# A change to a kernel

A Trainium2 kernel in Tile for eight cores. Each change is traced through the code before it is run; then its result is given, and at the end why.

## The inputs

From the reference program:

~~~python
D_MODEL = 1024
BATCH = 1
SEQ = 2048
DEPTH = 1
GLA_HEADS = 4
GLA_DK = 64
GLA_DV = 128
GLA_QK_WIDTH = GLA_HEADS * GLA_DK
GLA_WIDTH = GLA_HEADS * GLA_DV
GATE_RANK = 16
GATE_NORMALIZER = 16.0
CHUNK = 64
CONV_WIDTH = D_MODEL // 2
CONV_GROUPS = 8
CONV_K = 3
MIX_WIDTH = GLA_WIDTH + CONV_WIDTH
D_FF = int(math.ceil(8 * D_MODEL / 3 / 256) * 256)
NORM_EPS = 1e-6
COL_Q = GLA_QK_WIDTH
COL_K = GLA_QK_WIDTH
COL_V = GLA_WIDTH
COL_G = GLA_WIDTH
COL_A = GATE_RANK
COL_CB = CONV_WIDTH
COL_CC = CONV_WIDTH
COL_CH = CONV_WIDTH
IN_COLS = COL_Q + COL_K + COL_V + COL_G + COL_A + COL_CB + COL_CC + COL_CH
kernel_name = "hymba_gla_shortconv_block"
_drawn_inputs = setup_float32
def setup_float32(seed: int = 0) -> dict:
    key = jax.random.key(0)
    ks = jax.random.split(key, 16)
    f32 = jnp.float32
    n = lambda k, shape, scale: (jax.random.normal(k, shape, f32) * scale)
    return {
        "x": n(ks[0], (BATCH, SEQ, D_MODEL), 1.0),
        "norm1_g": 1.0 + n(ks[1], (DEPTH, D_MODEL), 0.02),
        "w_in": n(ks[2], (DEPTH, D_MODEL, IN_COLS), D_MODEL ** -0.5),
        "w_gate_up": n(ks[3], (DEPTH, GATE_RANK, GLA_QK_WIDTH), GATE_RANK ** -0.5),
        "b_gate": n(ks[4], (DEPTH, GLA_QK_WIDTH), 0.01),
        "gla_norm_g": 1.0 + n(ks[5], (DEPTH, GLA_DV), 0.02),
        "conv_w": n(ks[6], (DEPTH, CONV_K, CONV_WIDTH), CONV_K ** -0.5),
        "w_out": n(ks[7], (DEPTH, MIX_WIDTH, D_MODEL), MIX_WIDTH ** -0.5),
        "norm2_g": 1.0 + n(ks[8], (DEPTH, D_MODEL), 0.02),
        "w_ffn_gate": n(ks[9], (DEPTH, D_MODEL, D_FF), D_MODEL ** -0.5),
        "w_ffn_up": n(ks[10], (DEPTH, D_MODEL, D_FF), D_MODEL ** -0.5),
        "w_ffn_down": n(ks[11], (DEPTH, D_FF, D_MODEL), D_FF ** -0.5),
        "norm_f_g": 1.0 + n(ks[12], (D_MODEL,), 0.02),
    }
def setup_float32(seed=0):
    import zlib
    import numpy as np
    out = dict(_drawn_inputs(seed))
    spreads = {}
    factors = {'b_gate': 8.0, 'gla_norm_g': 6.834, 'norm2_g': 4.98, 'norm_f_g': 2.887}
    for name, (base, spread) in spreads.items():
        noise = np.random.default_rng([zlib.crc32(name.encode()), seed]).standard_normal(out[name].shape)
        drawn = base * np.exp(spread * noise) if base else spread * noise
        out[name] = __import__('jax').numpy.asarray(drawn.astype(out[name].dtype))
    for name, factor in factors.items():
        out[name] = (out[name] * factor).astype(out[name].dtype)
    return out
def setup_inputs():
    return {k: jnp.asarray(v).astype(jnp.bfloat16) for k, v in setup_float32(0).items()}
~~~

## The kernel

This version passes the check below.

~~~python
import numpy as np
import concourse.bass as bass
from concourse import mybir
from concourse.libnrt import PhysicalAddress
from concourse.replica_groups import get_dma_mask_from_physical, logical_to_physical_core_id
BF = mybir.dt.bfloat16
F32 = mybir.dt.float32
ACT = mybir.ActivationFunctionType
ALU = mybir.AluOpType
ENG = mybir.EngineType
D = 1024
FF = 2816
NB = FF // 128
EPS = 1e-6
CQ, CK, CV, CG, CA, CB, CC, CH = 0, 256, 512, 1024, 1536, 1552, 2064, 2576
GROUPS = [list(range(8))]
def input_shard_spec():
    return {}
def kernel(tc, ins, outs):
    with tc.sbuf_pool(name="P", bufs=1) as P, tc.sbuf_pool(name="F", bufs=1) as F, tc.sbuf_pool(
        name="W", bufs=1
    ) as W, tc.psum_pool(name="acc", bufs=4) as PA, tc.psum_pool(name="tp", bufs=2) as PT, tc.psum_pool(
        name="oo", bufs=1
    ) as PO, tc.manual_schedule(engines={ENG.PE, ENG.DVE, ENG.Activation, ENG.Pool, ENG.SP}):
        build(tc, ins, outs, P, F, W, PA, PT, PO)
def build(tc, ins, outs, P, F, W, PA, PT, PO):
    nc = tc.nc
    V, S, G, PE = nc.vector, nc.scalar, nc.gpsimd, nc.tensor
    out = outs[0]
    x = ins["x"]
    w_in, w_out = ins["w_in"][0], ins["w_out"][0]
    w_g, w_u, w_d = ins["w_ffn_gate"][0], ins["w_ffn_up"][0], ins["w_ffn_down"][0]
    SYNC = mybir.DependencyInfo(mybir.DependencyClass.Sync, mybir.DependencyReason.DATA)
    tab = np.zeros((8, 128, 17), np.float32)
    for r in range(8):
        tab[r, :, 0:8] = (np.arange(8) < r).astype(np.float32)
        tab[r, :, 8:16] = np.where(np.arange(8) < r, 0.0, -1e30)
        tab[r, :, 16] = float(r > 0)
    table = nc.inline_tensor(tab, name="rank_table")
    xs = [P.tile([128, D], BF, name=f"x{t}") for t in range(2)]
    xh = F.tile([2, D], BF, name="xh", offset=6144)
    rk = P.tile([128, 17], F32, name="rk")
    off = 0
    def wt(shape, name, dt=BF, at=None):
        nonlocal off
        n = int(np.prod(shape[1:])) * mybir.dt.size(dt)
        o = off if at is None else at
        t = W.tile(shape, dt, name=name, offset=o)
        if at is None:
            off += (n + 63) // 64 * 64
        return t
    held_behind = []
    def load(t, in_, eng=nc.sync):
        d = eng.dma_start(out=t, in_=in_)
        for b in held_behind:
            tc.add_manual_dep(d.ins, b.ins.name, SYNC, reason="exchange_first")
    wi = w_in.rearrange("(o p) c -> p o c", p=128)
    win = {}
    for name, c0, n in [
        ("A", CA, 16), ("K", CK, 256), ("V", CV, 512), ("Q", CQ, 256),
        ("CH", CH, 512), ("CC", CC, 512), ("CB", CB, 512), ("G", CG, 512),
    ]:
        win[name] = (wt([128, 8, n], f"w{name}"), wi[:, :, c0 : c0 + n])
    def load_rows(name, lo, hi, eng=nc.sync):
        o = slice(lo, hi)
        load(win[name][0][:, o, :], win[name][1][:, o, :], eng)
    rows1 = P.tile([8, 128], BF, name="rows1")
    G.dma_start(out=rows1[:], in_=ins["norm1_g"][0].rearrange("(o p) -> o p", p=128))
    load_rows("K", 0, 2, S)
    for arm in tc.SwitchCoreId([ENG.SP]):
        r = arm.logical % 8
        for t, lo, hi in ((0, 0, 512), (0, 512, 1024), (1, 0, 1024)):
            nc.sync.dma_start(
                out=xs[t][:, lo:hi], in_=x[0, r * 256 + t * 128 : r * 256 + t * 128 + 128, lo:hi]
            )
        load_rows("K", 2, 5)
        load_rows("K", 5, 8)
        hoff = (r * 256 + 2046) % 2048
        nc.sync.dma_start(out=xh[:], in_=x[0, hoff : hoff + 2, :])
        nc.sync.dma_start(out=rk[:], in_=table[r, :, :])
    load(win["A"][0][:], win["A"][1])
    for lo, hi in ((0, 2), (2, 5), (5, 8)):
        load_rows("V", lo, hi)
    for name in ("Q", "CH", "CC"):
        load(win[name][0][:], win[name][1])
    wA, wK, wV, wQ, wCH, wCC, wCB, wG = (win[n][0] for n in ("A", "K", "V", "Q", "CH", "CC", "CB", "G"))
    rows = P.tile([23, 128], BF, name="rows")
    wup = P.tile([16, 256], BF, name="wup")
    gf = P.tile([128, D], BF, name="gf")
    ident = P.tile([128, 128], BF, name="ident")
    cmf = P.tile([128, 128], F32, name="cmf", tag="oj")
    causal = P.tile([128, 128], mybir.dt.uint16, name="causal")
    warm = P.tile([128, 128], BF, name="warm")
    one = P.tile([128, 1], F32, name="one")
    rst = P.tile([128, 2, 8], F32, name="rst")
    qz = P.tile([128, 2, 2, 256], BF, name="qz")
    pT = [P.tile([128, 4, 128], BF, name=f"pT{c}") for c in range(2)]
    V.memset(warm[:], 0.0)
    V.memset(ident[:], 0.0)
    V.memset(cmf[:], 1.0)
    V.memset(one[:], 1.0)
    oneb = P.tile([128, 1], BF, name="oneb")
    G.memset(oneb[:], 1.0)
    mhalf = P.tile([128, 4], F32, name="mhalf")
    V.memset(mhalf[:], -0.5)
    V.memset(rst[:], 1.0)
    V.memset(rst[:, 1, 0:1], 0.0)
    for t in range(2):
        V.memset(qz[:, t], 0.0)
    for c in range(2):
        V.memset(pT[c][:], 0.0)
    G.affine_select(
        out=ident[:], in_=ident[:], pattern=[[-1, 128]], compare_op=ALU.not_equal, fill=1.0, base=0, channel_multiplier=1
    )
    G.dma_start(out=rows[8:10, :], in_=ins["b_gate"][0].rearrange("(o p) -> o p", p=128))
    G.dma_start(out=wup[:], in_=ins["w_gate_up"][0])
    G.dma_start(out=rows[0:8, :], in_=ins["norm2_g"][0].rearrange("(o p) -> o p", p=128))
    G.dma_start(out=rows[10:22, :], in_=ins["conv_w"][0].rearrange("j (o p) -> (j o) p", p=128))
    G.dma_start(out=rows[22:23, :], in_=ins["gla_norm_g"][:, :])
    tiny = P.tile([128, 3], F32, name="tiny")
    S.activation(tiny[:, 0:1], warm[:, 0:1], ACT.Softplus)
    wp = PA.tile([128, 128], F32, name="acc")
    for _ in range(21):
        PE.matmul(wp[:], warm[:], warm[:], start=True, stop=True)
    njunk = [0]
    def junk_():
        njunk[0] += 1
        return P.tile([128, D], BF, name=f"junk{njunk[0]}", tag="junk")
    def rstd(r, ss, extra=EPS, ps0=0):
        n, w = ss.shape[0], ss.shape[-1]
        if extra:
            G.tensor_scalar(r, ss, extra, None, ALU.add)
            ss = r
        G.tensor_tensor(r, ss, mhalf[ps0 : ps0 + n, 0:w], ALU.pow)
    def sq_acc(src, acc, n, ps=128, ds_=slice(0, D)):
        S.activation(junk_()[0:ps, ds_], src, ACT.Square, scale=float(n) ** -0.5, accum_out=acc)
    hps = []
    def evac(dst, c0, pa, pb, g):
        cols = slice(c0, c0 + 128)
        V.tensor_tensor(dst[:, 0:5, cols], pa[:], g[:, 0:5].unsqueeze(2).to_broadcast([128, 5, 128]), ALU.mult)
        for o in range(5, 8):
            S.activation(dst[:, o, cols], pb[:, o - 5, :], ACT.Copy, scale=g[:, o : o + 1])
    def evac8(dst, src, g, c0, n, lo, nd, hi):
        if nd > lo:
            V.tensor_tensor(
                dst[:, lo:nd, c0 : c0 + n],
                src[:, lo:nd, 0:n],
                g[:, lo:nd].unsqueeze(2).to_broadcast([128, nd - lo, n]),
                ALU.mult,
            )
        for o in range(nd, hi):
            S.activation(dst[:, o, c0 : c0 + n], src[:, o, 0:n], ACT.Copy, scale=g[:, o : o + 1])
    hT = P.tile([128, 8, 258], BF, name="hT", tag="hT")
    ssn = P.tile([128, 5], F32, name="ssn")
    msn = P.tile([128, 3], F32, name="msn")
    rsn = P.tile([128, 2], F32, name="rsn")
    rso = P.tile([128, 2], F32, name="rso")
    r2 = P.tile([128, 3], F32, name="r2")
    r2b = P.tile([128, 3, 2], BF, name="r2b")
    g1 = P.tile([128, 8], F32, name="g1")
    HF = D // 2
    dj = [P.tile([128, D], BF, name=f"sqs_{t}", tag=f"h{t}") for t in range(2)]
    def ssq_a(t):
        sq_acc(xs[t][:, 0:HF], ssn[:, 2 * t : 2 * t + 1], D, 128, slice(0, HF))
    def ssq_b(t):
        V.tensor_tensor_reduce(
            dj[t][:, 0:HF], xs[t][:, HF:D], xs[t][:, HF:D], 1.0 / D, EPS, ALU.mult, ALU.add, ssn[:, 2 * t + 1 : 2 * t + 2]
        )
    for t in range(2):
        hp3 = [
            PA.tile([128, 3, 128], BF, name="acc"),
            PA.tile([128, 2, 128], BF, name="acc"),
            PT.tile([128, 3, 128], BF, name="tp"),
        ]
        for o in range(8):
            if t == 0 and o == 4:
                g1p = PT.tile([128, 8], BF, name="tp")
                PE.transpose(g1p[:], rows1[:], ident[0:8, 0:8])
            i, k = (0, o) if o < 3 else (1, o - 3) if o < 5 else (2, o - 5)
            PE.transpose(hp3[i][:, k, :], xs[t][:, o * 128 : (o + 1) * 128], ident[:])
        hps.append(hp3)
    ssq_a(0)
    ssq_b(0)
    V.tensor_copy(g1[:], g1p[:])
    for t in range(2):
        c0 = 2 + t * 128
        for i, lo, n in ((1, 3, 2), (2, 5, 3)):
            V.tensor_tensor(
                hT[:, lo : lo + n, c0 : c0 + 128],
                hps[t][i][:],
                g1[:, lo : lo + n].unsqueeze(2).to_broadcast([128, n, 128]),
                ALU.mult,
            )
        for o in range(3):
            S.activation(hT[:, o, c0 : c0 + 128], hps[t][0][:, o, :], ACT.Copy, scale=g1[:, o : o + 1])
    ssq_a(1)
    ssq_b(1)
    sst = ssn[:, 0:4].rearrange("p (t h) -> p h t", t=2)
    G.tensor_tensor(msn[:, 0:2], sst[:, 0, :], sst[:, 1, :], ALU.add)
    rstd(rsn[:], msn[:, 0:2], 0.0)
    sq_acc(xh[:], ssn[0:2, 4:5], D, 2)
    G.affine_select(
        out=cmf[:], in_=cmf[:], pattern=[[1, 128]], compare_op=ALU.is_ge, fill=0.0, base=0, channel_multiplier=-1
    )
    G.dma_start(out=gf[:], in_=ins["norm_f_g"][:].partition_broadcast(128))
    def mm_T(dst, w, c0, m, lo=2, hi=258):
        for o in range(8):
            PE.matmul(dst, w[:, o, c0 : c0 + m], hT[:, o, lo:hi], start=(o == 0), stop=(o == 7))
    def mm_tok(dst, w, t):
        for o in range(8):
            PE.matmul(dst, hT[:, o, 2 + t * 128 : 130 + t * 128], w[:, o, :], start=(o == 0), stop=(o == 7))
    kp = PA.tile([128, 2, 256], F32, name="acc")
    ap_ = PA.tile([128, 2, 16], F32, name="acc")
    atok = P.tile([128, 2, 16], BF, name="atok")
    def half(dst, w, c0, m, t):
        cols = slice(t * 128, (t + 1) * 128)
        mm_T(dst[:, cols], w, c0, m, 2 + t * 128, 130 + t * 128)
    def a_mm(t):
        mm_tok(ap_[:, t, :], wA, t)
    v = P.tile([128, 2, 512], BF, name="v")
    vps = []
    def value_mm(t, lo, hi):
        if lo == 0:
            vps.append(PA.tile([128, 512], F32, name="acc"))
        for o in range(lo, hi):
            PE.matmul(
                vps[t][:], hT[:, o, 2 + t * 128 : 130 + t * 128], wV[:, o, :], start=(o == 0), stop=(o == 7)
            )
    half(kp[:, 0, :], wK, 0, 128, 0)
    half(kp[:, 1, :], wK, 128, 128, 0)
    a_mm(0)
    half(kp[:, 0, :], wK, 0, 128, 1)
    half(kp[:, 1, :], wK, 128, 128, 1)
    a_mm(1)
    svp = PT.tile([128, 23], BF, name="tp")
    PE.transpose(svp[:], rows[:], ident[0:23, 0:23])
    hph = PT.tile([128, 8, 2], BF, name="tp")
    for o in range(8):
        PE.transpose(hph[:, o, :], xh[:, o * 128 : (o + 1) * 128], ident[0:2, 0:2])
    sv = P.tile([128, 23], F32, name="sv")
    V.tensor_copy(sv[:], svp[:])
    g2, gg = sv[:, 0:8], sv[:, 22:23]
    nbg = P.tile([128, 2], F32, name="nbg")
    V.tensor_scalar(nbg[:], sv[:, 8:10], -1.0, None, ALU.mult)
    evac8(hT, hph, g1, 0, 2, 0, 8, 8)
    V.tensor_tensor(atok[:], ap_[:], rsn[:].unsqueeze(2).to_broadcast([128, 2, 16]), ALU.mult)
    value_mm(0, 0, 2)
    atp = PT.tile([16, 2, 128], BF, name="tp")
    for t in range(2):
        PE.transpose(atp[:, t, :], atok[:, t, :], ident[:])
    aT = P.tile([16, 256], BF, name="aT")
    V.tensor_copy(aT[:].rearrange("p (t n) -> p t n", t=2), atp[:])
    value_mm(1, 0, 2)
    zp = PA.tile([128, 2, 256], F32, name="acc")
    for p in range(2):
        PE.matmul(zp[:, p, :], wup[:, p * 128 : (p + 1) * 128], aT[:], start=True, stop=True)
    value_mm(0, 2, 5)
    value_mm(1, 2, 5)
    value_mm(0, 5, 8)
    V.reciprocal(r2[:, 0:2], msn[:, 0:2])
    G.tensor_scalar(msn[0:2, 2:3], ssn[0:2, 4:5], EPS, None, ALU.add)
    G.tensor_scalar(rso[:], rsn[:], 128.0**-0.5, None, ALU.mult)
    value_mm(1, 5, 8)
    L = F.tile([128, 2, 256], F32, name="L", offset=0)
    B = F.tile([128, 2, 256], F32, name="B", offset=2048)
    Bc = F.tile([128, 2, 256], F32, name="Bc", offset=4096)
    E1 = F.tile([128, 2, 256], F32, name="E1", offset=6144)
    E2 = F.tile([128, 2, 256], F32, name="E2", offset=8192)
    for p in range(2):
        S.activation(L[:, p, :], zp[:, p, :], ACT.Softplus, bias=nbg[:, p : p + 1], scale=-1.0)
    S.activation(tiny[:, 1:2], L[:, 1, 0:1], ACT.Exp, scale=-1.0)
    snd = P.tile([128, 260], BF, name="snd")
    for p in range(2):
        V.tensor_tensor_scan(
            B[:, p, :], one[:].to_broadcast([128, 256]), L[:, p, :], 0.0, ALU.mult, ALU.add
        )
    for p in range(2):
        for c in range(2):
            s = slice(c * 128, (c + 1) * 128)
            (V if p else G).tensor_scalar(
                Bc[:, p, s], B[:, p, s], B[:, p, c * 128 + 63 : c * 128 + 64], None, ALU.subtract
            )
    V.reciprocal(r2[0:2, 2:3], msn[0:2, 2:3])
    V.tensor_copy(r2b[:, 0:2, 0], r2[:, 0:2])
    V.tensor_tensor(r2[0:2, 2:3], r2[0:2, 2:3], rk[0:2, 16:17], ALU.mult)
    V.tensor_tensor(r2b[:, 0:2, 1], r2[:, 0:2], r2b[:, 0:2, 0], ALU.subtract)
    kT = P.tile([128, 2, 256], BF, name="kT")
    for p in range(2):
        S.activation(E2[:, p, :], Bc[:, p, :], ACT.Exp, scale=1.0 / 16)
    for t in range(2):
        S.activation(v[:, t, :], vps[t][:], ACT.Copy, scale=r2[:, t : t + 1])
    V.tensor_copy(r2b[0:2, 2, 0:1], r2[0:2, 2:3])
    V.tensor_tensor(r2b[0:2, 2, 1:2], r2[0:2, 2:3], r2b[0:2, 2, 0:1], ALU.subtract)
    for p in range(2):
        V.tensor_tensor(kT[:, p, :], kp[:, p, :], E2[:, p, :], ALU.mult)
    df = P.tile([128, 4, 2], F32, name="df")
    ex = P.tile([128, 4, 2], F32, name="ex")
    et = P.tile([128, 2, 2], F32, name="et")
    V.tensor_copy(df[:, 0, :], Bc[:, :, 127])
    V.tensor_copy(df[:, 1, :], Bc[:, :, 255])
    V.tensor_copy(df[:, 2, :], B[:, :, 63])
    V.tensor_tensor(df[:, 3, :], B[:, :, 191], B[:, :, 127], ALU.subtract)
    V.tensor_copy(snd[:, 256:258], B[:, :, 255])
    V.tensor_tensor(snd[:, 258:260], B[:, :, 255], snd[:, 256:258], ALU.subtract)
    qp = PA.tile([128, 2, 256], F32, name="acc")
    mm_T(qp[:, 0, :], wQ, 0, 128)
    ktok = P.tile([128, 2, 2, 128], BF, name="ktok")
    ktp = [PT.tile([128, 2, 128], BF, name="tp") for c in range(2)]
    for p in range(2):
        for c in range(2):
            PE.transpose(ktp[c][:, p, :], kT[:, p, c * 128 : (c + 1) * 128], ident[:])
    S.copy(ktok[:, 0, :, :], ktp[0][:])
    V.tensor_copy(ktok[:, 1, :, :], ktp[1][:])
    S.activation(ex[:], df[:], ACT.Exp, scale=-1.0 / 16)
    V.tensor_tensor(et[:, 0, :], ex[:, 0, :], ex[:, 2, :], ALU.mult)
    V.tensor_tensor(et[:, 1, :], ex[:, 1, :], ex[:, 3, :], ALU.mult)
    V.tensor_copy(causal[:], cmf[:])
    chs, us = [], []
    def conv_h(ct):
        hp_ = PA.tile([128, 258], F32, name="acc")
        mm_T(hp_[:], wCH, ct * 128, 128, 0, 258)
        t = P.tile([128, 258], BF, name=f"chs{ct}")
        S.copy(t[:], hp_[:])
        chs.append(t)
    def conv_r(ct):
        G.tensor_tensor(chs[ct][:], chs[ct][:], R2[:], ALU.mult)
    rp = PA.tile([128, 258], F32, name="acc")
    for c0, n, t in ((0, 2, 2), (2, 128, 0), (130, 128, 1)):
        for i in range(2):
            PE.matmul(
                rp[:, c0 : c0 + n],
                r2b[0:n, t, i : i + 1].to_broadcast([n, 128]),
                ident[0:n, 0:n],
                start=(i == 0),
                stop=(i == 1),
            )
    KV = P.tile([128, 2, 2, 128], F32, name="KV")
    for c in range(2):
        tp_ = PA.tile([128, 2, 256], F32, name="acc")
        for p in range(2):
            PE.matmul(tp_[:, p, :], ktok[:, c, p, :], v[:, c, p * 256 : (p + 1) * 256], start=True, stop=True)
        for hh in range(2):
            s = slice(hh * 64, hh * 64 + 64)
            src = tp_[s, :, hh * 128 : hh * 128 + 128]
            if c == 0:
                for p in range(2):
                    S.activation(KV[s, c, p, :], src[:, p, :], ACT.Copy, scale=ex[s, c, p : p + 1])
            else:
                V.tensor_tensor(
                    KV[s, c, :, :], src, ex[s, c, :].unsqueeze(2).to_broadcast([64, 2, 128]), ALU.mult
                )
    S.activation(E1[:], Bc[:], ACT.Exp, scale=-1.0 / 16)
    R2 = P.tile([128, 258], F32, name="R2")
    mm_T(qp[:, 1, :], wQ, 128, 128)
    conv_h(0)
    for p in range(2):
        V.scalar_tensor_tensor(
            snd[:, p * 128 : (p + 1) * 128], KV[:, 0, p, :], et[:, 1, p : p + 1], KV[:, 1, p, :], ALU.mult, ALU.add
        )
    V.tensor_copy(R2[:], rp[:])
    rcv = P.tile([128, 8, 260], BF, name="rcv")
    with tc.collective(replica_groups=GROUPS, shared_outs=[rcv[:]], sems=1) as cc:
        (rs,) = cc.sems
        inc = cc.remote_dma_broadcast_einops(rcv[:], snd[:], remote_sem=rs, repeat="R p f -> S p R f")
        cc.wait_inc(rs, inc, acquire=[rcv[:]])
        held_behind.append(cc.last_trigger)
    for name in ("CB", "G"):
        for hf in range(2):
            load_rows(name, 4 * hf, 4 * hf + 4)
    wO = wt([128, 8, D], "wO")
    wo_v = w_out.rearrange("(o p) c -> p o c", p=128)
    for o in range(0, 8, 2):
        load(wO[:, o : o + 2, :], wo_v[:, o : o + 2, :])
    FC = [(0, 512), (512, 512), (1024, 512), (1536, 512), (2048, 512), (2560, 256)]
    wg_v = w_g.rearrange("(o p) c -> p o c", p=128)
    wu_v = w_u.rearrange("(o p) c -> p o c", p=128)
    g_start = off
    wGs, wUs = [], []
    def load_gu(i, at=None):
        c0, n = FC[i]
        a = wt([128, 8, n], f"wg{i}", at=at)
        load(a[:], wg_v[:, :, c0 : c0 + n])
        b = wt([128, 8, n], f"wu{i}", at=None if at is None else at + n * 16)
        load(b[:], wu_v[:, :, c0 : c0 + n])
        wGs.append(a)
        wUs.append(b)
    for i in range(4):
        load_gu(i)
    held_behind.clear()
    mT = P.tile([128, 8, 256], BF, name="mT")
    ys = {}
    def conv_c(ct):
        cp_ = PA.tile([128, 258], F32, name="acc")
        mm_T(cp_[:], wCC, ct * 128, 128, 0, 258)
        u = P.tile([128, 258], BF, name=f"u{ct}")
        V.tensor_tensor(u[:], cp_[:], chs[ct][:], ALU.mult)
        us.append(u)
    def cw(j, ct):
        return sv[:, 10 + j * 4 + ct : 11 + j * 4 + ct]
    def tap0(ct):
        ys[ct] = P.tile([128, 256], F32, name=f"yy{ct}", tag=f"yy{ct % 3}")
        S.activation(ys[ct][:], us[ct][:, 0:256], ACT.Copy, scale=cw(0, ct))
    yb = {}
    def tap1(ct):
        V.scalar_tensor_tensor(ys[ct][:], us[ct][:, 1:257], cw(1, ct), ys[ct][:], ALU.mult, ALU.add)
    def tap2(ct):
        yb[ct] = P.tile([128, 256], BF, name=f"y{ct}")
        V.scalar_tensor_tensor(yb[ct][:], us[ct][:, 2:258], cw(2, ct), ys[ct][:], ALU.mult, ALU.add)
    def conv_b(ct):
        bp_ = PA.tile([128, 256], F32, name="acc")
        mm_T(bp_[:], wCB, ct * 128, 128)
        V.tensor_tensor(mT[:, 4 + ct, :], bp_[:], yb[ct][:], ALU.mult)
    for p in range(2):
        for hh in range(2):
            s = slice(hh * 64, hh * 64 + 64)
            V.scalar_tensor_tensor(qz[s, p, hh, :], qp[s, p, :], 0.125, E1[s, p, :], ALU.mult, ALU.mult)
    conv_r(0)
    for ct in range(1, 3):
        conv_h(ct)
        conv_r(ct)
    tb = P.tile([128, 2, 8], F32, name="tb")
    cs = P.tile([128, 2, 8], F32, name="cs")
    wj = P.tile([128, 2, 8], F32, name="wj")
    ST = P.tile([128, 2, 128], F32, name="ST")
    Sc = P.tile([128, 2, 2, 128], BF, name="Sc")
    S1 = P.tile([128, 2, 128], F32, name="S1")
    wS = F.tile([128, 7, 128], F32, name="wS", offset=0)
    def prefix():
        V.tensor_tensor(
            tb[:],
            rcv[:, :, 256:258].rearrange("p j c -> p c j"),
            rcv[:, :, 258:260].rearrange("p j c -> p c j"),
            ALU.add,
        )
        V.tensor_tensor(tb[:], tb[:], rk[:, 0:8].unsqueeze(1).to_broadcast([128, 2, 8]), ALU.mult)
        V.tensor_tensor_scan(
            cs[:].rearrange("p a b -> p (a b)"),
            rst[:].rearrange("p a b -> p (a b)"),
            tb[:].rearrange("p a b -> p (a b)"),
            0.0,
            ALU.mult,
            ALU.add,
        )
        for p in range(2):
            V.scalar_tensor_tensor(tb[:, p, :], cs[:, p, :], cs[:, p, 7:8], rk[:, 8:16], ALU.subtract, ALU.add)
        S.activation(wj[:], tb[:], ACT.Exp, scale=1.0 / 16)
        S.activation(tiny[:, 2:3], wj[:, 0, 0:1], ACT.Silu)
        G.tensor_tensor(wS[:], rcv[:, 0:7, 128:256], wj[:, 1, 0:7].unsqueeze(2).to_broadcast([128, 7, 128]), ALU.mult)
        G.tensor_tensor(wS[:, 0:3, :], wS[:, 0:3, :], wS[:, 3:6, :], ALU.add)
        G.tensor_tensor(wS[:, 0, :], wS[:, 0, :], wS[:, 1, :], ALU.add)
        G.tensor_tensor(wS[:, 2, :], wS[:, 2, :], wS[:, 6, :], ALU.add)
        G.tensor_tensor(ST[:, 1, :], wS[:, 0, :], wS[:, 2, :], ALU.add)
    def cpred(c, sp):
        V.copy_predicated(
            pT[c][:], causal[:].unsqueeze(1).to_broadcast([128, 4, 128]), sp[:].rearrange("p a b c -> p (a b) c")
        )
    sps = []
    op = [PO.tile([128, 512], F32, name=f"o{c}") for c in range(2)]
    for c in range(2):
        s = slice(c * 128, (c + 1) * 128)
        sp = PA.tile([128, 2, 2, 128], F32, name="acc")
        for p in range(2):
            PE.matmul(sp[:, p, :, :], kT[:, p, s], qz[:, p, :, s], start=True, stop=True)
        sps.append(sp)
    prefix()
    conv_h(3)
    conv_r(3)
    for c in range(2):
        cpred(c, sps[c])
    conv_c(0)
    tap0(0)
    def st0(j):
        if j == 0:
            V.tensor_scalar(ST[:, 0, :], rcv[:, 0, 0:128], wj[:, 0, 0:1], None, ALU.mult)
        else:
            V.scalar_tensor_tensor(
                ST[:, 0, :], rcv[:, j, 0:128], wj[:, 0, j : j + 1], ST[:, 0, :], ALU.mult, ALU.add
            )
    def sc(p, i):
        if i == 0:
            V.scalar_tensor_tensor(S1[:, p, :], ST[:, p, :], et[:, 0, p : p + 1], KV[:, 0, p, :], ALU.mult, ALU.add)
        elif i == 1:
            V.tensor_scalar(Sc[:, 0, p, :], ST[:, p, :], ex[:, 2, p : p + 1], None, ALU.mult)
        else:
            V.tensor_scalar(Sc[:, 1, p, :], S1[:, p, :], ex[:, 3, p : p + 1], None, ALU.mult)
    for j in range(4):
        st0(j)
    conv_c(1)
    tap0(1)
    st0(4)
    tap1(0)
    st0(5)
    tap2(0)
    st0(6)
    for c in range(2):
        for hd in range(4):
            PE.matmul(
                op[c][:, hd * 128 : (hd + 1) * 128],
                pT[c][:, hd, :],
                v[:, c, hd * 128 : (hd + 1) * 128],
                start=(hd == 0),
                stop=False,
                skip_group_check=True,
            )
    conv_c(2)
    tap0(2)
    for p in range(2):
        sc(p, 0)
    for p in range(2):
        sc(p, 1)
    tap1(1)
    for p in range(2):
        sc(p, 2)
    conv_c(3)
    tap0(3)
    tap2(1)
    ss4 = P.tile([128, 2, 4], F32, name="ss4")
    r4 = P.tile([128, 2, 4], F32, name="r4")
    def inter(t):
        s = slice(t * 128, (t + 1) * 128)
        for hd in range(4):
            PE.matmul(
                op[t][:, hd * 128 : (hd + 1) * 128],
                qz[:, hd // 2, hd % 2, s],
                Sc[:, t, hd // 2, :],
                start=False,
                stop=(hd == 3),
                skip_group_check=True,
            )
        oj = P.tile([128, 128], F32, name=f"oj{t}", tag="oj")
        for hd in range(4):
            S.activation(
                oj[:],
                op[t][:, hd * 128 : (hd + 1) * 128],
                ACT.Square,
                scale=rso[:, t : t + 1],
                accum_out=ss4[:, t, hd : hd + 1],
            )
        rstd(r4[:, t, :], ss4[:, t, :])
    sg = P.tile([128, 2, 512], BF, name="sg")
    def gate(t):
        gp = PA.tile([128, 512], F32, name="acc")
        mm_tok(gp[:], wG, t)
        S.activation(sg[:, t, :], gp[:], ACT.Silu, scale=rsn[:, t : t + 1])
    def onorm(t):
        on = P.tile([128, 512], BF, name=f"on{t}")
        for hd in range(4):
            hs = slice(hd * 128, (hd + 1) * 128)
            V.scalar_tensor_tensor(on[:, hs], op[t][:, hs], r4[:, t, hd : hd + 1], sg[:, t, hs], ALU.mult, ALU.mult)
        return on
    def o_to_T(t, on):
        otp = PT.tile([128, 4, 128], BF, name="tp")
        for hd in range(4):
            PE.transpose(otp[:, hd, :], on[:, hd * 128 : (hd + 1) * 128], ident[:])
        V.tensor_scalar(mT[:, 0:4, t * 128 : (t + 1) * 128], otp[:], gg, None, ALU.mult)
    conv_b(0)
    tap1(2)
    tap2(2)
    conv_b(1)
    inter(0)
    tap1(3)
    tap2(3)
    inter(1)
    gate(0)
    conv_b(2)
    on0 = onorm(0)
    gate(1)
    o_to_T(0, on0)
    on1 = onorm(1)
    conv_b(3)
    x1 = [P.tile([128, D], F32, name=f"x1_{t}") for t in range(2)]
    h2T = P.tile([128, 8, 256], BF, name="h2T", tag="hT")
    ss2 = P.tile([128, 2, 4], F32, name="ss2")
    rs2 = P.tile([128, 2], F32, name="rs2")
    h2 = {}
    def proj(t, n, mid=None, defer=False):
        s = slice(t * 128, (t + 1) * 128)
        mp = PA.tile([128, 512], F32, name="acc")
        for o in range(8):
            PE.matmul(mp[:], mT[:, o, s], wO[:, o, n * 512 : (n + 1) * 512], start=(o == 0), stop=(o == 7))
            if o == 3 and mid:
                mid()
        for q, (lo, hi) in enumerate([(0, 512)] if n == 0 else [(0, 256), (256, 512)]):
            ds_ = slice(n * 512 + lo, n * 512 + hi)
            V.scalar_tensor_tensor(
                x1[t][:, ds_], mp[:, lo:hi], rsn[:, t : t + 1], xs[t][:, ds_], ALU.mult, ALU.add
            )
            if not defer:
                sq_acc(x1[t][:, ds_], ss2[:, t, n + q : n + q + 1], D, 128, ds_)
        if n == 0 and not defer:
            proj_eps(t)
    def proj_eps(t):
        G.tensor_scalar(ss2[:, t, 3:4], ss2[:, t, 0:1], EPS, None, ALU.add)
    def norm2_a(t):
        G.tensor_tensor(ss2[:, t, 3:4], ss2[:, t, 3:4], ss2[:, t, 1:2], ALU.add)
        G.tensor_tensor(ss2[:, t, 3:4], ss2[:, t, 3:4], ss2[:, t, 2:3], ALU.add)
        rstd(rs2[:, t : t + 1], ss2[:, t, 3:4], 0.0)
        hh = P.tile([128, D], BF, name=f"h2_{t}", tag=f"h{t}")
        V.tensor_scalar(hh[:, 0:640], x1[t][:, 0:640], rs2[:, t : t + 1], None, ALU.mult)
        S.activation(hh[:, 640:1024], x1[t][:, 640:1024], ACT.Copy, scale=rs2[:, t : t + 1])
        h2[t] = hh
    def norm2_b(t):
        pa = PT.tile([128, 5, 128], BF, name="tp")
        pb = PT.tile([128, 3, 128], BF, name="tp")
        for o in range(8):
            PE.transpose(pa[:, o, :] if o < 5 else pb[:, o - 5, :], h2[t][:, o * 128 : (o + 1) * 128], ident[:])
        evac(h2T, t * 128, pa, pb, g2)
    fT = F.tile([128, NB, 256], BF, name="fT", offset=0)
    nu = [0]
    def unit(f, t0, n):
        ci, c0 = f // 4, (f % 4) * 128
        gu = PA.tile([128, 2, n], F32, name="acc")
        for k, w in enumerate((wGs[ci], wUs[ci])):
            for o in range(8):
                PE.matmul(
                    gu[:, k, :], w[:, o, c0 : c0 + 128], h2T[:, o, t0 : t0 + n], start=(o == 0), stop=(o == 7)
                )
        sgt = P.tile([128, n], BF, name=f"sgt{nu[0]}", tag=f"sgt{nu[0] % 3}")
        nu[0] += 1
        S.activation(sgt[:], gu[:, 0, :], ACT.Silu)
        V.tensor_tensor(fT[:, f, t0 : t0 + n], gu[:, 1, :], sgt[:], ALU.mult)
    proj(0, 0)
    o_to_T(1, on1)
    proj(0, 1)
    norm2_a(0)
    proj(1, 0, defer=True)
    def mid1():
        norm2_b(0)
        sq_acc(x1[1][:, 0:512], ss2[:, 1, 0:1], D, 128, slice(0, 512))
        proj_eps(1)
    proj(1, 1, mid=mid1)
    NS = 6
    unit(0, 0, 128)
    norm2_a(1)
    unit(1, 0, 128)
    unit(2, 0, 128)
    unit(3, 0, 128)
    norm2_b(1)
    unit(4, 0, 128)
    unit(5, 0, 128)
    load_gu(4, 0)
    load_gu(5, 16384)
    wd_v = w_d.rearrange("(o p) c -> p o c", p=128)
    wDs = []
    def load_d(a, b, at):
        t = wt([128, b - a, D], f"wD{a}", at=at)
        load(t[:], wd_v[:, a:b, :])
        wDs.extend((t, i) for i in range(b - a))
    load_d(0, 6, 24576)
    load_d(6, 12, 36864)
    for f in range(NS):
        unit(f, 128, 128)
    for f in range(NS, NB):
        unit(f, 0, 256)
    S.activation(tiny[:, 0:1], one[:], ACT.Sqrt)
    load_d(12, 20, g_start)
    load_d(20, 22, g_start + 16384)
    ev = [wt([128, 8, D], f"every{t}", at=g_start + 32768 + t * 16384) for t in range(2)]
    ov = out[0].rearrange("(r t p) d -> t p r d", r=8, t=2)
    with tc.collective(
        replica_groups=GROUPS, shared_outs=[ev[0][:], ev[1][:]], sems=6, alternate_barrier_sems=True
    ) as cc:
        def deliver(k, t, ps, fo):
            for arm in tc.SwitchCoreId([ENG.Pool, ENG.SP]):
                r = arm.logical % 8
                me = arm.pa.phys
                if r:
                    dst = logical_to_physical_core_id(arm.logical - r, arm.node_id_4)
                    to = PhysicalAddress.from_phys(dst, node_id=arm.node_id_4)
                    cc.remote_dma(
                        ev[t][ps, r, :],
                        fo[ps, :],
                        remote_sem=cc.sems[2 * k + r // 4],
                        pid=to.pnc,
                        routing_id=to.rid,
                        dma_engine_mask=get_dma_mask_from_physical(me, dst),
                    )
                else:
                    cc.wait_entry_barrier(synchronizes=[ev[t][ps]])
                    nc.sync.dma_start(out=ov[t][ps, 0, :], in_=fo[ps, :])
                    for g, rs in enumerate((range(1, 4), range(4, 8))):
                        total = 0
                        for q in rs:
                            peer = logical_to_physical_core_id(arm.logical + q, arm.node_id_4)
                            total += get_dma_mask_from_physical(peer, me).bit_count()
                        sl = slice(rs[0], rs[-1] + 1)
                        cc.wait_inc(cc.sems[2 * k + g], total, acquire=[ev[t][ps, sl, :]])
                        nc.sync.dma_start(out=ov[t][ps, sl, :], in_=ev[t][ps, sl, :])
        yT = P.tile([128, 8, 128], BF, name="yT")
        pieces = [(48, 128, 128), (0, 48, 48)]
        xo = [wt([128, D], "xo", F32, at=0), x1[1]]
        xg = [wt([128, D], f"xg{b}", F32, at=4096 + 4096 * b) for b in range(2)]
        fo1 = [wt([128, D], f"fo_1{b}", at=12288 + 2048 * b) for b in range(2)]
        G.memset(yT[:, :, 0:48], 0.0)
        xhl = wt([128, 2, 256], "xhl", at=16384)
        sqT = wt([128, 2, 128], "sqT", at=16384 + 1024)
        G.tensor_copy(xhl[:, 0, :], x1[1][:, 768:1024])
        G.tensor_tensor(xhl[:, 1, :], x1[1][:, 768:1024], xhl[:, 0, :], ALU.subtract)
        G.memset(sqT[:, :, 0:48], 0.0)
        parts = [(0, 2), (2, 4), (4, 6), (6, 7), (7, 8)]
        LAST, TL = len(parts) - 1, 3
        st = {}
        def down_mm(b, i, mid=None, at=0):
            if i == 0:
                st[b] = dict(
                    ss=P.tile([128, 7], F32, name=f"ssl{b}"),
                    rf=P.tile([128, 1], F32, name=f"rfl{b}"),
                    sp=None,
                )
            lo, hi = parts[i]
            c0, c1, _ = pieces[b]
            acc = PA.tile([128, hi - lo, c1 - c0], F32, name="acc")
            for o in range(lo, hi):
                for f in range(NB):
                    PE.matmul(
                        acc[:, o - lo, :],
                        wDs[f][0][:, wDs[f][1], o * 128 : (o + 1) * 128],
                        fT[:, f, 128 + c0 : 128 + c1],
                        start=(f == 0),
                        stop=(f == NB - 1 and i < TL),
                    )
                    if mid and o == lo and f == at:
                        mid()
                if i >= TL:
                    for k in range(2):
                        PE.matmul(
                            acc[:, 0, :],
                            xhl[:, k, (o - 6) * 128 : (o - 5) * 128],
                            ident[:, c0:c1],
                            start=False,
                            stop=(k == 1),
                        )
            if i >= TL:
                V.tensor_copy(yT[:, lo, c0:c1], acc[:, 0, :])
                S.activation(sqT[:, i - TL, c0:c1], acc[:, 0, :], ACT.Square, scale=1.0 / 32)
            else:
                V.tensor_copy(yT[:, lo:hi, c0:c1], acc[:])
        def down_tok(b, i):
            lo, hi = parts[i]
            top = pieces[b][2]
            ps = slice(0, top)
            ss = st[b]["ss"]
            if i >= TL:
                if i == TL:
                    st[b]["sp"] = PA.tile([128, 1], F32, name="acc")
                sp = st[b]["sp"]
                PE.matmul(sp[:], sqT[:, i - TL, :], oneb[:], start=(i == TL), stop=(i == LAST))
            tpb = PT.tile([128, hi - lo, 128], BF, name="tp")
            for o in range(lo, hi):
                PE.transpose(tpb[:, o - lo, :], yT[:, o, :], ident[:])
            ds_ = slice(lo * 128, hi * 128)
            if i < TL:
                xv = xo[b][ps, ds_]
                x3 = xv.rearrange("p (o d) -> p o d", d=128)
                V.tensor_tensor(x3, tpb[ps], x1[1][ps, ds_].rearrange("p (o d) -> p o d", d=128), ALU.add)
                S.activation(junk_()[ps, ds_], xv, ACT.Square, scale=1.0 / 32, accum_out=ss[ps, i : i + 1])
                G.tensor_tensor(xg[b][ps, ds_], xv, gf[ps, ds_], ALU.mult)
                if i == 0:
                    G.tensor_scalar(ss[ps, 5:6], ss[ps, 0:1], EPS, None, ALU.add)
                else:
                    G.tensor_tensor(ss[ps, 5:6], ss[ps, 5:6], ss[ps, i : i + 1], ALU.add)
            else:
                if i == LAST:
                    S.activation(ss[ps, 6:7], sp[ps, :], ACT.Sqrt, bias=ss[ps, 5:6])
                V.tensor_tensor(xg[b][ps, ds_], tpb[ps, 0, :], gf[ps, ds_], ALU.mult)
            if i == LAST:
                rf = st[b]["rf"]
                V.reciprocal(rf[ps, :], ss[ps, 6:7])
                V.tensor_scalar(fo1[b][ps, 0:640], xg[b][ps, 0:640], rf[ps, :], None, ALU.mult)
                S.activation(fo1[b][ps, 640:1024], xg[b][ps, 640:1024], ACT.Copy, scale=rf[ps, :])
        ssf = P.tile([128, 3], F32, name="ssf")
        fo = P.tile([128, D], BF, name="fo_0", tag="h0")
        for n in range(2):
            ns = slice(n * 512, (n + 1) * 512)
            dp = PA.tile([128, 512], F32, name="acc")
            for f in range(NB):
                PE.matmul(
                    dp[:], fT[:, f, 0:128], wDs[f][0][:, wDs[f][1], ns], start=(f == 0), stop=(f == NB - 1)
                )
            V.tensor_tensor(x1[0][:, ns], dp[:], x1[0][:, ns], ALU.add)
            sq_acc(x1[0][:, ns], ssf[:, n : n + 1], D, 128, ns)
        V.tensor_scalar(ssf[:, 2:3], ssf[:, 0:1], ssf[:, 1:2], EPS, ALU.add, ALU.add)
        rstd(ssf[:, 0:1], ssf[:, 2:3], 0.0)
        for n in range(2):
            ns = slice(n * 512, (n + 1) * 512)
            V.scalar_tensor_tensor(fo[:, ns], x1[0][:, ns], ssf[:, 0:1], gf[:, ns], ALU.mult, ALU.mult)
        down_mm(0, 0)
        deliver(0, 0, slice(0, 128), fo)
        steps = [(b, i) for b in range(2) for i in range(LAST + 1)]
        for prev, cur in zip(steps, steps[1:]):
            tok = lambda: down_tok(*prev)
            down_mm(*cur, mid=tok, at=14 if cur[1] == LAST else 20)
            if prev == (0, LAST):
                deliver(1, 1, slice(48, 128), fo1[0])
        down_tok(1, LAST)
        deliver(2, 1, slice(0, 48), fo1[1])
~~~

## The check

Each version is built for the chip and then run in the instruction-level simulator with its race detector on. The run must end, and the outputs must be finite and agree with the reference within bounds. A version can fail by a data race, a semaphore race, a deadlock, NaN or inf, wrong values, a read of memory that it has not written, or a refusal by the build. The simulator fills memory that was never written with NaN and refuses most reads of bytes that still belong to an earlier tile. Tile gives a tile its slot at its first write; tiles of one tag take their slots in the order in which the code first writes them, while other ready work may be reordered; a deadlock over slots is found when the kernel is built. The race detector takes semaphore waits and drains, with what follows from them, as order. Queue order serves between TensorE's matmuls and transposes, except in the row-tile case below; on another engine it does not order a compute instruction's write after an earlier compute instruction's read, whatever the distance. It also counts as data races, when nothing orders them, two engines on one PSUM bank and 32-partition quadrant, reads included; two matmuls from different row tiles of one tiling mode into one bank and quadrant; and two Pool instructions in which different Q7 cores both read or both write the same 16 partitions, the cores being counted from each operand's start partition. A wait on an engine's compute instruction covers its earlier compute instructions. Most reads of SBUF or PSUM bytes last written under another tensor's name are refused, padding included.

## Change 1, to the kernel above

~~~diff
--- before.py
+++ after.py
@@ -692,23 +692,24 @@
         xg = [wt([128, D], f"xg{b}", F32, at=4096 + 4096 * b) for b in range(2)]
         fo1 = [wt([128, D], f"fo_1{b}", at=12288 + 2048 * b) for b in range(2)]
         G.memset(yT[:, :, 0:48], 0.0)
-        xhl = wt([128, 2, 256], "xhl", at=16384)
-        sqT = wt([128, 2, 128], "sqT", at=16384 + 1024)
-        G.tensor_copy(xhl[:, 0, :], x1[1][:, 768:1024])
-        G.tensor_tensor(xhl[:, 1, :], x1[1][:, 768:1024], xhl[:, 0, :], ALU.subtract)
+        xhl = wt([128, 2, 512], "xhl", at=16384)
+        sqT = wt([128, 4, 128], "sqT", at=16384 + 2048)
+        G.tensor_copy(xhl[:, 0, :], x1[1][:, 512:1024])
+        G.tensor_tensor(xhl[:, 1, :], x1[1][:, 512:1024], xhl[:, 0, :], ALU.subtract)
         G.memset(sqT[:, :, 0:48], 0.0)
         parts = [(0, 2), (2, 4), (4, 6), (6, 7), (7, 8)]
-        LAST, TL = len(parts) - 1, 3
+        LAST = len(parts) - 1
+        TL = [3, 2]
         st = {}
-        def down_mm(b, i, mid=None, at=0):
+        def down_mm(b, i, mids={}):
             if i == 0:
                 st[b] = dict(
                     ss=P.tile([128, 7], F32, name=f"ssl{b}"),
                     rf=P.tile([128, 1], F32, name=f"rfl{b}"),
-                    sp=None,
                 )
             lo, hi = parts[i]
             c0, c1, _ = pieces[b]
+            late = i >= TL[b]
             acc = PA.tile([128, hi - lo, c1 - c0], F32, name="acc")
             for o in range(lo, hi):
                 for f in range(NB):
@@ -717,57 +718,65 @@
                         wDs[f][0][:, wDs[f][1], o * 128 : (o + 1) * 128],
                         fT[:, f, 128 + c0 : 128 + c1],
                         start=(f == 0),
-                        stop=(f == NB - 1 and i < TL),
+                        stop=(f == NB - 1 and not late),
                     )
-                    if mid and o == lo and f == at:
-                        mid()
-                if i >= TL:
+                    n = (o - lo) * NB + f
+                    if n in mids:
+                        mids[n]()
+                if late:
                     for k in range(2):
                         PE.matmul(
-                            acc[:, 0, :],
-                            xhl[:, k, (o - 6) * 128 : (o - 5) * 128],
+                            acc[:, o - lo, :],
+                            xhl[:, k, (o - 4) * 128 : (o - 3) * 128],
                             ident[:, c0:c1],
                             start=False,
                             stop=(k == 1),
                         )
-            if i >= TL:
-                V.tensor_copy(yT[:, lo, c0:c1], acc[:, 0, :])
-                S.activation(sqT[:, i - TL, c0:c1], acc[:, 0, :], ACT.Square, scale=1.0 / 32)
+            if "end" in mids:
+                mids["end"]()
+            if late:
+                S.activation(sqT[:, lo - 4 : hi - 4, c0:c1], acc[:], ACT.Square, scale=1.0 / 32)
+                V.tensor_copy(yT[:, lo:hi, c0:c1], acc[:])
             else:
-                V.tensor_copy(yT[:, lo:hi, c0:c1], acc[:])
-        def down_tok(b, i):
+                (V.tensor_copy if b else S.copy)(yT[:, lo:hi, c0:c1], acc[:])
+        def down_pe(b, i):
             lo, hi = parts[i]
-            top = pieces[b][2]
-            ps = slice(0, top)
-            ss = st[b]["ss"]
-            if i >= TL:
-                if i == TL:
+            if i >= TL[b]:
+                if i == TL[b]:
                     st[b]["sp"] = PA.tile([128, 1], F32, name="acc")
-                sp = st[b]["sp"]
-                PE.matmul(sp[:], sqT[:, i - TL, :], oneb[:], start=(i == TL), stop=(i == LAST))
-            tpb = PT.tile([128, hi - lo, 128], BF, name="tp")
+                for o in range(lo, hi):
+                    PE.matmul(
+                        st[b]["sp"][:], sqT[:, o - 4, :], oneb[:], start=(o == parts[TL[b]][0]), stop=(o == 7)
+                    )
+            st[b][i] = PT.tile([128, hi - lo, 128], BF, name="tp")
             for o in range(lo, hi):
-                PE.transpose(tpb[:, o - lo, :], yT[:, o, :], ident[:])
+                PE.transpose(st[b][i][:, o - lo, :], yT[:, o, :], ident[:])
+        def down_post(b, i):
+            lo, hi = parts[i]
+            ps = slice(0, pieces[b][2])
+            ss, rf, tpb = st[b]["ss"], st[b]["rf"], st[b][i]
             ds_ = slice(lo * 128, hi * 128)
-            if i < TL:
+            three = lambda a: a[ps, ds_].rearrange("p (o d) -> p o d", d=128)
+            if i < TL[b]:
                 xv = xo[b][ps, ds_]
-                x3 = xv.rearrange("p (o d) -> p o d", d=128)
-                V.tensor_tensor(x3, tpb[ps], x1[1][ps, ds_].rearrange("p (o d) -> p o d", d=128), ALU.add)
+                V.tensor_tensor(three(xo[b]), tpb[ps], three(x1[1]), ALU.add)
                 S.activation(junk_()[ps, ds_], xv, ACT.Square, scale=1.0 / 32, accum_out=ss[ps, i : i + 1])
                 G.tensor_tensor(xg[b][ps, ds_], xv, gf[ps, ds_], ALU.mult)
                 if i == 0:
                     G.tensor_scalar(ss[ps, 5:6], ss[ps, 0:1], EPS, None, ALU.add)
                 else:
                     G.tensor_tensor(ss[ps, 5:6], ss[ps, 5:6], ss[ps, i : i + 1], ALU.add)
-            else:
-                if i == LAST:
-                    S.activation(ss[ps, 6:7], sp[ps, :], ACT.Sqrt, bias=ss[ps, 5:6])
-                V.tensor_tensor(xg[b][ps, ds_], tpb[ps, 0, :], gf[ps, ds_], ALU.mult)
+                return
             if i == LAST:
-                rf = st[b]["rf"]
+                S.activation(ss[ps, 6:7], st[b]["sp"][ps, :], ACT.Sqrt, bias=ss[ps, 5:6])
+            V.tensor_tensor(three(xg[b]), tpb[ps], three(gf), ALU.mult)
+            if i == LAST:
                 V.reciprocal(rf[ps, :], ss[ps, 6:7])
                 V.tensor_scalar(fo1[b][ps, 0:640], xg[b][ps, 0:640], rf[ps, :], None, ALU.mult)
                 S.activation(fo1[b][ps, 640:1024], xg[b][ps, 640:1024], ACT.Copy, scale=rf[ps, :])
+        def down_tok(b, i):
+            down_pe(b, i)
+            down_post(b, i)
         ssf = P.tile([128, 3], F32, name="ssf")
         fo = P.tile([128, D], BF, name="fo_0", tag="h0")
         for n in range(2):
@@ -786,11 +795,16 @@
             V.scalar_tensor_tensor(fo[:, ns], x1[0][:, ns], ssf[:, 0:1], gf[:, ns], ALU.mult, ALU.mult)
         down_mm(0, 0)
         deliver(0, 0, slice(0, 128), fo)
-        steps = [(b, i) for b in range(2) for i in range(LAST + 1)]
-        for prev, cur in zip(steps, steps[1:]):
-            tok = lambda: down_tok(*prev)
-            down_mm(*cur, mid=tok, at=14 if cur[1] == LAST else 20)
-            if prev == (0, LAST):
-                deliver(1, 1, slice(48, 128), fo1[0])
+        for i in range(1, LAST):
+            down_mm(0, i)
+            down_tok(0, i - 1)
+        down_mm(0, LAST, {18: lambda: down_tok(0, LAST - 1)})
+        down_mm(1, 0, {20: lambda: down_tok(0, LAST)})
+        deliver(1, 1, slice(48, 128), fo1[0])
+        down_mm(1, 1, {34: lambda: down_tok(1, 0)})
+        down_mm(1, 2, {22: lambda: down_tok(1, 1)})
+        down_mm(1, 3)
+        down_mm(1, 4, {4: lambda: down_tok(1, 2), "end": lambda: down_pe(1, 3)})
+        down_post(1, 3)
         down_tok(1, LAST)
         deliver(2, 1, slice(0, 48), fo1[1])
~~~

### Trace

1. The diff, hunk by hunk.
   - `xhl` grows to [128, 2, 512] at W offset 16384. `sqT` grows to [128, 4, 128] at 18432. The two Pool fills now cover columns 512:1024 of `x1[1]`.
   - `TL` becomes `[3, 2]`, per piece. `down_mm` takes a dict `mids` of callbacks keyed by matmul number, plus `"end"`.
   - The late branch now handles several column blocks. `sqT` gets the slice `lo - 4 : hi - 4` and `yT` the slice `lo:hi`. The early evacuation goes to ScalarE for b = 0.
   - `down_tok` is split into `down_pe` (the `sp` matmuls and the transposes, tag `tp`) and `down_post`.
   - The step loop is unrolled by hand with new callback positions.

2. Space. `xhl` is 2·512·2 = 2048 bytes, covering 16384 to 18432. `sqT` is 4·128·2 = 1024 bytes, covering 18432 to 19456. Earlier, `load_gu(5, 16384)` placed `wg5` at 16384 (8·256·2 = 4096 bytes) and `wu5` at 20480. Both new tiles therefore lie inside the old `wg5`. `fo1` ends at 16384 and `wD0` starts at 24576, so no live tile is overlapped.

3. Are the residual columns indexed correctly? For o = 4 the slice is `xhl[:, k, 0:128]`, which is `x1` columns 512:640. For o = 7 it is 384:512, which is columns 896:1024. Pool writes all 512 columns of both halves before any reader. The output `acc[:, o - lo, :]` matches the block. Values agree.

4. Are the accumulation groups in one bank safe? For (1,2), `acc` is [128, 2, 48] fp32, 384 bytes in one bank. Block o = 4 runs f = 0..21 and then the two residual matmuls, closing with `stop=(k == 1)`. Only then does o = 5 issue `start`. That start clears the bank's written bits but not its data, as the Trainium skill's PSUM page states, and o = 4 adds nothing afterwards. The sums hold.

5. Callback numbers. A two-block part has n = 0..43, so 34 and 22 occur. A one-block part has n = 0..21, so 18 and 4 occur. (1,0) has 44 matmuls, so 20 occurs. Every callback fires once, inline, so the lambdas have no late-binding problem.

6. Could the slots deadlock? In the tail, first writes of `acc` run (1,2), (1,3), (1,4), then `sp` at n = 4 of (1,4). By then (1,2) and (1,3) have their evacuations issued, and four slots cover these tiles. Tag `tp` has two slots: (1,2) and then (1,3). The tile for (1,4) reuses the slot of (1,2), whose reader in `down_post(1, 2)` was issued inside `down_mm(1, 4)`. For b = 0, `sp` is first written in (0,4) and last read inside (1,0), with only two `acc` tiles in between. No cycle of waits appears.

7. Does each `down_pe` see its `yT`? `down_pe(1, 2)` comes after `down_mm(1, 2)` wrote `yT[:, 4:6, 0:48]`. `down_pe(1, 3)` at `"end"` follows the write of block 6. The transposes read all 128 columns. Columns 48:128 were written by piece 0 for all eight blocks, and columns 0:48 were first cleared by `G.memset(yT[:, :, 0:48], 0.0)`. Every byte of `yT` has a writer under its own name.

8. The same question for `sqT`: who writes each column that the `sp` matmul reads? The operand is `sqT[:, o - 4, :]`, all 128 columns.
   - The memset covers indices 0..3, columns 0:48 only.
   - Piece 0 has c0 = 48, c1 = 128 and `TL[0] = 3`. Its late parts are (6, 7) and (7, 8), so `sqT[:, lo - 4 : hi - 4, c0:c1]` writes index 2 and then index 3, columns 48:128.
   - Piece 0 part 2, blocks 4 and 5, is early because 2 < 3. It writes `yT` by `S.copy` and never touches `sqT`.
   - Piece 1 has c0 = 0, c1 = 48 and `TL[1] = 2`. Part (4, 6) writes indices 0 and 1, columns 0:48. Parts 3 and 4 write indices 2 and 3, columns 0:48.

   Hence indices 0 and 1, columns 48:128, have no writer at all.

9. Are those columns really read? Piece 0 starts `sp` at i = 3 and reads only indices 2 and 3, which are complete. Piece 1 starts at i = 2: `down_pe(1, 2)`, called at n = 4 of `down_mm(1, 4)`, runs o = 4 and o = 5 with `sqT[:, 0, :]` and `sqT[:, 1, :]` as the stationary operand. For index 0, columns 48:128 are bytes 18432 + 96 = 18528 to 18688. These were last written by the load of `wg5`, which spans 16384 to 20480, so the operand takes in bytes of another tile's name.

10. Does it matter that only 48 rows are used? `sp` row m depends only on stationary column m, and `down_post` reads `sp[ps, :]` with ps = 0:48. The stale columns affect rows 48:128 alone, so the delivered values would be right. The check, however, refuses the read itself, whatever becomes of its result. In the earlier version `sqT` had two blocks and piece 0 filled columns 48:128 of both, so the gap arises from the unequal `TL`.

11. Remaining places. ScalarE and VectorE both read the late `acc` bank; Tile orders two engines on one bank. The swapped issue order is harmless, since both only read it. The `ss` chain for piece 1 uses parts 0 and 1 with EPS added once, and blocks 4 to 7 come through `sp`, so the mean square is complete. `three(xg[b])`, `tpb[ps]` and `three(gf)` are all [48, 2, 128] at part 2, with one PSUM input. The Pool fills use SBUF only, and Tile orders the second's read of `xhl[:, 0, :]` after the first's write.

12. Weighing. Nothing at build time shows a refusal or a cycle. The read in step 9 has no writer on any schedule, so it is certain. The forecast is that the run stops when the first `sp` matmul of piece 1 reads `sqT` columns 48:128, still holding `wg5` bytes.

Verdict before the run: it reads memory that it has not written, or goes out of bounds (chance of passing: 4 in 100).

### Result

The version read memory that it had not written, or went out of bounds.

~~~text
concourse.bass_interp.WorkerFailure: Worker process crashed during simulation: 2 (exit code 1), 4 (exit code 1), 6 (exit code 1)
Worker 2 raised RuntimeError: Attempt to read data for sbuf tensor sqT_5024 (id: 165) accessed memory that's potentially conflicting with
- wg5_4557 (line 48, id: 128)
(The other workers' errors are in this exception's `raised`, and on stderr.)
~~~

## Trying a fix

Step 9 of the trace found this fault: `sqT_5024` is the operand of piece 1's first `sp` matmul, and `wg5_4557` last wrote columns 48:128 of indices 0 and 1. The memset must clear those columns too, before any square lands.

~~~diff
--- before.py
+++ after.py
@@ -697,5 +697,5 @@
         G.tensor_copy(xhl[:, 0, :], x1[1][:, 512:1024])
         G.tensor_tensor(xhl[:, 1, :], x1[1][:, 512:1024], xhl[:, 0, :], ALU.subtract)
-        G.memset(sqT[:, :, 0:48], 0.0)
+        G.memset(sqT[:], 0.0)
         parts = [(0, 2), (2, 4), (4, 6), (6, 7), (7, 8)]
         LAST = len(parts) - 1
~~~

All 1024 bytes per partition of `sqT` now have a writer under its own name, and the zeros reach only unused rows of `sp`. The new cost is an overlap between the memset and piece 0's squares in columns 48:128, which Tile orders because the memset is issued first. Space and slots stay as they were. A second fault behind the stopped read is the remaining risk, and the walk over slots and groups shows none. Chance of passing: 94 in 100.

The patched version passed the check.

The run confirms that a full memset of `sqT` gives the operand its missing writer; the patched version was not run on a chip. It cures the read, but its write now overlaps piece 0's squares at indices 2 and 3. "must clear" is too strong: a stationary slice 0:48 for piece 1, with output `sp[0:48]`, would avoid the columns. "only unused rows" is loose: piece 0's Sqrt reads rows 0:48, which are not delivered.

## Why change 1 failed

The check's rule decides: most reads of SBUF or PSUM bytes last written under another tensor's name are refused, this matmul's stationary operand included, whatever becomes of the result. Before the change one `TL = 3` served both pieces, so piece 0's squares filled the rest of every index that piece 1 read. By the code a chip would deliver the same values with or without the wider memset, since stationary column m feeds only output row m, as `lhsT.T @ rhs` in the Trainium skill's TensorE page implies.

The trace in hindsight. Steps 8 and 9 decided it, and the byte range in step 9 recounts correctly (18432 + 48·2, then 80·2 bytes). Step 6 miscounts for b = 0 with "only two `acc` tiles in between": between the first write of `sp`, inside `down_mm(0, LAST)`, and its last read, inside `down_mm(1, 0)`, one `acc` tile is first written, that of (1, 0). The tile of (0, 4) came before `sp`. The patched version passes the check, so the slots of step 6 held at the build and the orders of step 11 in the simulator.

To carry over. When a bound shared by two pieces becomes one per piece, recheck every operand read at full width: list which piece writes each column of each index, since one piece may have been filling the columns that the other only reads.
